# A change to a kernel

A Trainium2 kernel in raw Bass. Each change is traced through the code before it is run; then its result is given, and at the end why.

## The inputs

From the reference program:

~~~python
D_MODEL = 1024
BATCH = 1
SEQ = 128
DEPTH = 2
DEC_BATCH = 1
DEC_SEQ = 128
PAST_LEN = 128
GRID_W = 64
EPS = 1e-6
MIN_GATE = 1e-30
ROPE_BASE = 10000.0
Q_BLOCK = 128
H_DA = 8
DA_QK = 32
DA_V = 64
H_RET = 4
RET_DK = 64
RET_DV = 64
RET_CHUNK = 64
H_HG = 4
HG_DK = 64
HG_DV = 64
HG_CHUNK = 16
D_DA_QK = H_DA * 2 * DA_QK
D_DA_V = H_DA * DA_V
D_RET_QK = H_RET * RET_DK
D_RET_V = H_RET * RET_DV
D_HG_K = H_HG * HG_DK
D_HG_V = H_HG * HG_DV
IN_SPLITS = (D_DA_QK, D_DA_QK, D_DA_V,
             D_RET_QK, D_RET_QK, D_RET_V, D_RET_V,
             D_HG_K, D_HG_K, D_HG_K, D_HG_V, D_HG_V)
D_IN = 2 * D_DA_QK + D_DA_V + 2 * D_RET_QK + 2 * D_RET_V + 3 * D_HG_K + 2 * D_HG_V
D_MIX = D_DA_V + D_RET_V + D_HG_V
N_EXPERTS = 16
N_GROUPS = 4
EXPERTS_PER_GROUP = 4
TOP_K = 2
D_EXPERT = 512
MASKED_SCORE = -2.0
kernel_name = "hybrid_diffusion_prefix_step"
~~~

The reference program's inputs, by name, type and shape:

~~~text
x_prompt: float32 [1, 128, 1024]
x_sample: float32 [1, 128, 1024]
cache_k: float32 [1, 2, 128, 8, 2, 32]
cache_v: float32 [1, 2, 128, 8, 64]
state_ret: float32 [1, 2, 2, 4, 64, 64]
state_hgrn: float32 [1, 2, 2, 4, 64, 64]
c: float32 [1, 1024]
c_ctx: float32 [1024]
w_in: float32 [2, 1024, 3840]
w_out: float32 [2, 1024, 1024]
w_ada: float32 [2, 1024, 6144]
b_ada: float32 [2, 6144]
norm_mix: float32 [2, 1024]
norm_ffn: float32 [2, 1024]
da_qnorm: float32 [2, 32]
da_knorm: float32 [2, 32]
da_lambda: float32 [2, 4, 32]
da_subln: float32 [2, 64]
ret_decay: float32 [2, 2, 4]
ret_norm: float32 [2, 64]
hg_lb: float32 [2, 256]
hg_norm: float32 [2, 64]
w_router: float32 [1024, 16]
router_bias: float32 [16]
w_gate: float32 [2, 16, 1024, 512]
w_up: float32 [2, 16, 1024, 512]
w_down: float32 [2, 16, 512, 1024]
~~~

## The kernel

This version passes the check below. Parts that the changes do not touch are left out, as marked.

~~~python
import itertools
import math
from contextlib import ExitStack
import numpy as np
import concourse.bass as bass
from concourse import mybir
from concourse.alu_op_type import AluOpType as ALU
P = 128
D = 1024
KC = D // P
L = 2
NG = 2
D_IN = 3840
NH, DQ, DV = 8, 32, 64
HR, DR = 4, 64
NE, DE = 16, 512
KE = DE // P
SLOTS = 64
EPS = 1e-6
NLV = 7
N_ROW = 392
# ... lines 22 to 29 stand in the diff
BLK = 512
FAR = 1024.0
# ... lines 32 to 41 stand in the diff
LN_LOW = 2.0 ** -60
GRID_W = 64
def host_constants():
# ... lines 45 to 68 left out
    c["slot"] = np.tile(np.arange(SLOTS)[None], (P, 1))
# ... lines 70 to 79 left out
        self.count, self.found, self.where, self.turn = {}, {}, "start", 0
# ... lines 81 to 102 left out
class Counts:
    def __init__(self, led, sem):
        self.led, self.sem, self.l, self.t = led, sem, 0, 0
        self.cum = {0: 0}
        self.last = None
# ... lines 108 to 116 left out
    def before(self, sem, l=None):
        return self.value(sem, f"L{self.l if l is None else l}", 0)
    def of(self, *label, l=None):
        return self.sem(self.find(label, l)[0])
    def at(self, *label, l=None):
        return self.value(*self.find(label, l))
    def makes(self, *label):
        self.last = (label[0], *self.led.made(label[0], label))
        return self.sem(label[0])
    def last_value(self):
        return self.value(*self.last)
    def claim(self, b):
        where, n = self.led.made(f"bank{b}_claim")
        t = self.led.totals
        for w in SECTIONS:
            t[(f"bank{b}_free", w)] = t.get((f"bank{b}_full", w), 0)
        return self.value(f"bank{b}_free", where, n - 1)
    def fills(self, b, *label):
        self.led.made(f"bank{b}_full", label)
        return self.sem(f"bank{b}_full")
    def freed(self, read, *label):
        sem, where, n = self.find(read)
        sem = sem.replace("_full", "_free")
        if label:
            self.led.found[((where, self.led.turn) if where[0] == "T" else where, *label)] = (sem, where, n)
        self.last = (sem, where, n)
        return self.sem(sem)
# ... lines 144 to 151 left out
def build(nc, io, known, final=False):
# ... lines 153 to 155 left out
    led = Ledger(known)
    led.final = final
    ap = io["ap"]
    v = nc.vector
    with ExitStack() as ctx:
        sems = {}
        def S(name):
            if name not in sems:
                sems[name] = ctx.enter_context(nc.semaphore(name))
            return sems[name]
        def sb(name, *shape):
            return ctx.enter_context(nc.sbuf_tensor(name, [P, *shape], f32))
        ps = ctx.enter_context(nc.psum_tensor("ps", [P, 8, BLK], f32))
# ... lines 169 to 172 left out
        hnT = sb("hnT", KC, NG * P)
        modX, modG = sb("modX", BLK), sb("modG", BLK)
        modTs = sb("modT", L, 4, KC, NG)
        C = {}
# ... lines 177 to 187 left out
        epsc = sb("epsc", 1)
# ... lines 189 to 200 left out
        wrt, rbias = C["wrt"].rearrange("p (k e) -> p k e", k=KC), C["rbias"]
# ... lines 202 to 208 left out
        stat = sb("stat", NG, 64)
        sq, t1, nsq = sb("sq", D), sb("t1", D), sb("nsq", BLK)
        xy = sb("xy", 2, HR, NG * P)
        X, Y = xy[:, 0], xy[:, 1]
# ... lines 213 to 239 left out
        seat, seatG, picked_token, seatT1 = (by_group(pf[:, 4 * D + i * NG * P:4 * D + (i + 1) * NG * P]) for i in range(4))
        seatT = (by_group(part(modX, 0, NG * P)), seatT1, by_group(part(modX, NG * P, NG * P)))
        gathered_rows = (sq[:].rearrange("p (k q) -> p k q", k=KC), t1[:].rearrange("p (k q) -> p k q", k=KC))
        rows = xs[:].rearrange("p g (k q) -> p g k q", k=KC)
        gbuf1 = xy[:].rearrange("p a h t -> p a (h t)")
# ... lines 245 to 257 left out
        def tok(g):
            return slice(g * P, (g + 1) * P)
# ... lines 260 to 270 left out
            return 0 if g == 0 else 1 - p
        gates_out = ap["gates"]
        rows_out = [ap[f"token_rows{l}"] for l in range(L)]
# ... lines 274 to 283 stand in the diff
        def count_of_rounds(e, i):
            e.sem_inc(S("rounds_seen"), 1)
            return e.value_load(roundsi[0:1, one(i)], min_val=0, max_val=4 * L)
        @block.sync
        def _(sp):
# ... lines 289 to 291 left out
            for s in range(N_SLOTS):
                sp.sem_inc(c.makes(f"slot{s}_used"), 1)
            def load(dst_cols, src, s=None):
# ... lines 295 to 301 left out
                sp.wait_ge(S(f"slot{s}_used"), c.value(f"slot{s}_used", where, n - 1))
                sp.dma_start(dst_cols(s), src).then_inc(S(f"slot{s}_loaded"), 16)
            def load_ada(l, what, k):
                wide = lambda s: ring[:, s:s + 1].rearrange("p o k n -> p o (k n)").rearrange("p o (v n) -> p o v n", v=2)
                a, b = ADA[what]
                load(wide, w_ada[:, one(l), k, a:b + 1:b - a])
            for l in range(L):
# ... lines 309 to 312 left out
                def first_loads(*labels, slots):
                    for label in labels:
                        sp.wait_ge(c.of(*label), c.at(*label))
                        sp.sem_inc(S("homes_seen"), 1)
                    led.where = f"T{l}"
                    for s in slots:
                        load(flat_slot, experts[0, TURN_ORDER[l].index(s)], s)
                        led.made(f"slot{s}_load", n=TURNS - 1)
                    led.where = f"L{l}"
                def keep(home, *labels):
                    for label in labels:
                        sp.wait_ge(c.of(*label), c.at(*label))
                        sp.sem_inc(S("homes_seen"), 1)
                    sp.dma_start(kept[home], experts[KEPT.index(home), TURN_LOADS - 1]).then_inc(S(f"{home}_kept"), 16)
# ... lines 327 to 330 left out
                if l:
                    for home in ("wT", "e1"):
                        sp.wait_ge(S(f"{home}_spent"), c.cum[l])
                        sp.sem_inc(S("homes_seen"), 1)
                for (name, col, n), behind in zip(IN_BLOCKS, ADA_BEHIND[l]):
# ... lines 336 to 342 left out
                    for step in itertools.islice(steps, behind):
                        load_ada(*step)
                keep("fa", ("hkd",))
                for step in steps:
                    load_ada(*step)
                for half in range(2):
                    for r in range(2):
# ... lines 350 to 373 stand in the diff
                until = sp.alloc_register(f"blocks_until{l}")
                with sp.Fori(TURNS * c.cum[l] + 1 if l else 1, until) as r:
                    nth = sp.snap(r % TURNS)
                    for at, s in enumerate(TURN_ORDER[l]):
                        sp.wait_ge(S(f"slot{s}_used"), led.value(f"slot{s}_used", f"T{l}", 0, c.cum, 0) + r)
                        sp.dma_start(flat_slot(s), experts[bass.ds(nth, 1), at].rearrange("i p m -> p (i m)")).then_inc(S(f"slot{s}_loaded"), 16)
# ... lines 380 to 384 left out
        def _(pe):
# ... lines 386 to 391 left out
            def pay(ins):
                if owed:
                    s = owed.pop(0)
                    ins.then_inc(S(f"{s}_spent" if s in KEPT else f"slot{s}_used"), 1)
                return ins
            def slot(s=None):
                if s is None:
                    s = n_slots[0] % RING
                    n_slots[0] += 1
                pe.wait_ge(S(f"slot{s}_loaded"), c.loads(s))
                return s
            def sweep(out, lhs, rhs, n, free_group=False):
                for k in range(n):
                    last = mm(out, lhs(k), rhs(k), start=(k == 0), stop=(k == n - 1), skip_group_check=free_group)
                    if k < n - 1:
                        pay(last)
                return last
            def step_pattern(i, d):
                return C["tri"][:, (2 * i + d) * P:(2 * i + d + 1) * P]
            def bank_of_transposes(label, sources, b=None):
                if b is None:
                    b = (0, 3)[n_tr[0] % 2]
                    n_tr[0] += 1
                pe.wait_ge(S(f"bank{b}_free"), c.claim(b))
                for i, src in enumerate(sources):
                    last = nc.tensor.transpose(ps[:, b, i * P:(i + 1) * P], src, C["ident"][:])
                    if i < len(sources) - 1:
                        pay(last)
                last.then_inc(c.fills(b, *label), 1)
            def transposed(stage, rows, g, banks=(None, None)):
                pe.wait_ge(c.of(rows, g), c.at(rows, g))
                xv = xs[:, g].rearrange("p (k q) -> p k q", k=KC)
                for h in range(2):
                    bank_of_transposes((stage + "T", g, h), [xv[:, 4 * h + k, :] for k in range(4)], banks[h])
            def stream_zeros(b, n):
                for _ in range(n):
                    mm(ps[:, b, :], zeros[:, 0:P], zeros[:, 0:BLK], start=True, stop=True, skip_group_check=True)
# ... lines 429 to 433 left out
            def normalized_group(stage, factors, g, ahead=None, first=None):
                xv = xs[:, g].rearrange("p (k q) -> p k q", k=KC)
                for h in range(2):
                    b = claim_for_norm() if h or first is None else first
                    if not h and ahead is not None:
                        ahead(b)
                    pe.wait_ge(c.of(factors, g, h), c.at(factors, g, h))
                    for k in range(KH):
                        last = nc.tensor.transpose(ps[:, b, k * P:(k + 1) * P], xv[:, KH * h + k, :], C["ident"][:])
                        if k < KH - 1:
                            pay(last)
                    last.then_inc(c.fills(b, stage + "T", g, h), 1)
            def copied_group(stage, g):
                for h in range(2):
                    pe.wait_ge(c.of(stage + "S", g, h), c.at(stage + "S", g, h))
            for b in range(8):
                pe.sem_inc(c.makes(f"bank{b}_free"), 1)
            pe.wait_ge(c.of("silT"), c.at("silT"))
            ada_done = [0, 0]
            def ada_step(l, what, k):
                b = 1
                if k == 0:
                    pe.wait_ge(S(f"bank{b}_free"), c.claim(b))
# ... lines 457 to 463 left out
                if k == KC - 1:
                    last.then_inc(c.fills(b, "ada", l, what), 1)
# ... lines 466 to 470 left out
            for l in range(L):
# ... lines 472 to 474 left out
                def modulation_by_feature(l, norm, b=0):
                    pe.wait_ge(c.of("modX", l, norm), c.at("modX", l, norm))
                    pe.wait_ge(S(f"bank{b}_free"), c.claim(b))
                    for k in range(KH):
                        last = nc.tensor.transpose(ps[:, b, k * P:(k + 1) * P], modX[:, k * P:(k + 1) * P], C["ident"][:])
                        if k < KH - 1:
                            pay(last)
# ... lines 482 to 491 stand in the diff
                    for step in EARLY[0:5]:
                        ada_step(*step)
                        stream_zeros(b, 3)
                    pe.wait_ge(c.of("begin_dma"), c.at("begin_dma"))
                    normalized_group("hn1", "xn1", 0, first=b)
                    normalized_group("hn1", "xn1", 1)
# ... lines 498 to 502 left out
                def wait_for_input(g, half):
# ... lines 504 to 506 left out
                def next_bank():
                    b = next(turn_of_banks)
                    pe.wait_ge(S(f"bank{b}_free"), c.claim(b))
                    return b
                def by_head(name, p, ss):
# ... lines 512 to 520 left out
                    last.then_inc(c.fills(b, "projP", name, p), 1)
# ... lines 522 to 608 left out
                def end_state(i, name, vals):
                    b = 2
                    pe.wait_ge(S(f"bank{b}_free"), c.claim(b))
                    pe.wait_ge(c.of(name + "kdS"), c.at(name + "kdS"))
                    for h in range(HR):
                        last = mm(ps[:, b, h * DR:(h + 1) * DR], kd[:, i, h, :], proj[:, 0, vals + h * DR:vals + (h + 1) * DR], start=True, stop=True)
                    last.then_inc(c.fills(b, name + "state"), 1)
# ... lines 616 to 758 left out
                bank_of_transposes(("rkd",), [rkT[:, hp, tok(0)] for hp in range(2)], next(turn_of_banks))
                b = by_token("s", 1, 0, ss)
                ret_values(0)
                by_token("s", 1, 1, ss, b)
                ada_behind("s")
                da_values(1, 1)
# ... lines 765 to 814 stand in the diff
                mm(ps[:, 2, NE:2 * NE], C["ones"][:], picked[:, 0], start=False, stop=True, skip_group_check=True)
                for g in range(NG):
                    last = mm(ps[:, 2, 2 * NE:3 * NE], C["ones"][:], picked[:, g], start=(g == 0), stop=(g == 1), skip_group_check=True)
                last.then_inc(c.fills(2, "ahead"), 1)
                for g in range(NG):
# ... lines 820 to 826 stand in the diff
                c.cum[l + 1] = count_of_rounds(pe, l + 1)
                with pe.Fori(c.cum[l], c.cum[l + 1]) as r:
                    c.t = r
                    led.where = f"T{l}"
                    led.found[((led.where, 0), "seat", 0)] = ("seat", led.where, 0)
                    def gather():
                        led.turn = 0
                        pe.wait_ge(c.of("seat", 0), c.at("seat", 0))
                        for half in range(2):
                            pe.wait_ge(S(f"bank{half}_free"), c.claim(half))
# ... lines 837 to 841 left out
                            last.then_inc(c.fills(half, "xT", half), 1)
# ... lines 843 to 853 left out
                    def gathered_half(t, half):
                        led.turn = t
                        pe.wait_ge(c.of("gathered"), c.at("gathered"))
                        bank_of_transposes(("xT", half), [gathered_rows[t % 2][:, KH * half + k, :] for k in range(KH)], half)
                    def seats_turned(t, b, at=0):
                        led.turn = t
# ... lines 860 to 873 stand in the diff
                                    for e, s in enumerate(pair):
                                        last = mm(ps[64 * e:64 * e + 64, 2 + i, :], xT[:, KH * half + k, 64 * e:64 * e + 64], by_k(s, BLK)[:, k, :], start=(half == 0 and k == 0), stop=(half == 1 and k == KH - 1), skip_group_check=True)
                                        if k == KH - 1 and not (half and e):
                                            last.then_inc(S(f"slot{s}_used"), 1)
                                        elif not (half and e and k == KH - 1):
                                            pay(last)
                            owed.append(pair[1])
                            last.then_inc(c.fills(2 + i, "gu", i), 1)
# ... lines 882 to 892 left out
                        for h in range(2):
                            pe.wait_ge(S(f"bank{2 + h}_free"), c.claim(2 + h))
# ... lines 895 to 928 left out
        def _(dve):
# ... lines 930 to 932 left out
            step = ["dve_step"]
            def st(ins, *label):
                ins.then_inc(c.makes(*(label or (step[0],))), 1)
                dve.wait_ge(S(c.last[0]), c.last_value())
# ... lines 937 to 954 left out
            for l in range(L):
# ... lines 956 to 958 left out
                def normed(stage, g):
                    dve.wait_ge(c.of(stage + "r", g), c.at(stage + "r", g))
                    for h in range(2):
                        half = slice(h * BLK, (h + 1) * BLK)
                        st(ts(xs[:, g, half], x[:, g, half], stat[:, g, 2:3], None, ALU.mult), stage, g, h)
# ... lines 964 to 977 left out
                def shifted(stage, a, halves):
                    dve.wait_ge(c.of("modS", l, a, l=l - (a == 0)), c.at("modS", l, a, l=l - (a == 0)))
                    for g, h in halves:
                        dve.wait_ge(c.of(stage + "T", g, h), c.at(stage + "T", g, h))
                        b = c.bank(stage + "T", g, h)
                        for k in range(4):
                            kc = 4 * h + k
                            ins = ts(hnT[:, kc, tok(g)], ps[:, b, k * P:(k + 1) * P], modT[:, 2 * a + 1, kc, one(g)], modT[:, 2 * a, kc, one(g)], ALU.mult, ALU.add)
                        ins.then_inc(c.freed((stage + "T", g, h), stage + "S", g, h), 1)
                        dve.wait_ge(S(c.last[0]), c.last_value())
# ... lines 988 to 1043 left out
                def gates(p):
# ... lines 1045 to 1052 left out
                    for hl in range(2):
                        h = 2 * p + hl
                        for d, to in enumerate((X, Y)):
                            q = slice(64 * d, 64 * d + 64)
                            lab = ("hk", p) if (hl and d) else ()
# ... lines 1058 to 1107 left out
                def level(g, lv):
# ... lines 1109 to 1111 left out
                    keep = half_blocks(X[:, :, tok(g)], lv, 0)
# ... lines 1113 to 1115 left out
                    for r in range(2):
# ... lines 1117 to 1119 left out
                        lab = ("hA", g, lv) if r else ()
# ... lines 1121 to 1134 left out
                def normed_maps(g):
# ... lines 1136 to 1138 left out
                    for r in range(2):
                        lab = ("qkn", g) if (not g and r) else ()
# ... lines 1141 to 1185 left out
                def differences(g, p):
# ... lines 1187 to 1193 left out
                    for hd in range(n // 2):
# ... lines 1195 to 1197 left out
                        lab = ("wP", g, p) if hd == n // 2 - 1 else ()
                        st(stt(out=first, in0=second, scalar=inv[:, i0 + 1:i0 + 2], in1=first, op0=ALU.mult, op1=ALU.add), *lab)
                def ret_decayed(g):
                    for hl in range(2):
                        dve.wait_ge(c.of("rS", g, hl), c.at("rS", g, hl))
                        pick = lambda a: a.rearrange("p (hp hl) t -> p hl hp t", hl=2)[:, hl]
                        lab = ("rA", g) if hl else ()
# ... lines 1205 to 1260 left out
                tt(kd[:, 0].rearrange("p h (r d) -> p h r d", r=2), ps[:, c.bank("rkd"), 0:256].rearrange("p (h o d) -> p h o d", h=HR, o=1).broadcast_to([P, HR, 2, DR]), decend[:].rearrange("p h (r o) -> p h r o", o=1).broadcast_to([P, HR, 2, DR]), ALU.mult).then_inc(c.freed(("rkd",), "rkdS"), 1)
                dve.wait_ge(S(c.last[0]), c.last_value())
# ... lines 1263 to 1265 left out
                def mixed_columns(g):
                    dve.wait_ge(c.of("mixT", g, 0), c.at("mixT", g, 0))
                    v.tensor_copy(hnT[:, 0:KH, tok(g)], ps[:, c.bank("mixT", g, 0)].rearrange("p (k t) -> p k t", k=KH)).then_inc(c.freed(("mixT", g, 0), "mixS", g, 0), 1)
                    dve.wait_ge(S(c.last[0]), c.last_value())
                da_norm(1, 1)
# ... lines 1271 to 1290 stand in the diff
                st(ts(rt[:, 3], rt[:, 3], 1.0, None, ALU.add))
                st(v.reciprocal(sc, rt[:, 3]))
                st(tt(sel, sc, rbias[:].rearrange("p (o e) -> p o e", o=1).broadcast_to([P, NG, NE]), ALU.add))
# ... lines 1294 to 1323 left out
                red(need[:, 0:1], ps[:, 2, 2 * NE:3 * NE], ALU.max).then_inc(c.freed(("ahead",)), 1)
# ... lines 1325 to 1334 left out
                def gated_seats(t, to, *label):
                    for g in range(NG):
                        for e in range(2):
                            at = 2 * t + e
                            lab = label if g and e else ()
# ... lines 1340 to 1365 left out
                    v.tensor_copy(seatT[1], by_group(both[:, NG * P:2 * NG * P])).then_inc(c.freed(("seatT",), "seatTs"), 1)
# ... lines 1367 to 1388 left out
                            v.tensor_copy(seatT[(t + 2) % 3], by_group(ps[:, 1, 0:NG * P])).then_inc(c.freed(("seatT",), "seatTs"), 1)
# ... lines 1390 to 1405 left out
        def _(acte):
            c = Counts(led, S)
            led.where = "start"
            def st(ins, *label):
                ins.then_inc(c.makes(*(label or (step[0],))), 1)
                acte.wait_ge(S(c.last[0]), c.last_value())
            act_ = nc.scalar.activation
            step = ["act_step"]
            def ex_(out, in_, scale=1.0, **k):
                return act_(out, in_, AF.Exp, scale=scale, **k)
# ... lines 1416 to 1419 left out
            def evac(read, out, *label, fn=None):
# ... lines 1421 to 1423 left out
                (nc.scalar.copy(out, src) if fn is None else fn(src)).then_inc(c.freed(read, *label), 1)
                acte.wait_ge(S(c.last[0]), c.last_value())
            nc.scalar.preload_act_table_set("natural_log_exp_and_others")
            for name in ("stored", "mixed", "x2"):
                acte.sem_inc(c.makes(name), 1)
            acte.wait_ge(c.of("cond_dma"), c.at("cond_dma"))
            acte.wait_ge(c.of("eps"), c.at("eps"))
            st(ex_(sile[:].rearrange("p g k -> p (g k)"), condT[:].rearrange("p g k -> p (g k)"), -1.0), "sile", 0)
            led.found[(led.where, "sile")] = led.found[(led.where, "sile", 0)]
            acte.wait_ge(c.of("begin_dma"), c.at("begin_dma"))
            for l in range(L):
                c.l = l
                led.where = f"L{l}"
# ... lines 1437 to 1450 stand in the diff
                squares("xn1")
                acte.wait_ge(S("stored"), c.before("stored"))
                if l:
                    acte.wait_ge(S("stored_state"), c.before("stored_state"))
# ... lines 1455 to 1458 left out
                def shifted(stage, a):
                    acte.wait_ge(c.of("modS", l, a, l=l - (a == 0)), c.at("modS", l, a, l=l - (a == 0)))
                    for h in (1,):
                        acte.wait_ge(c.of(stage + "T", 1, h), c.at(stage + "T", 1, h))
                        b = c.bank(stage + "T", 1, h)
                        for k in range(4):
                            kc = 4 * h + k
                            ins = act_(hnT[:, kc, P:2 * P], ps[:, b, k * P:(k + 1) * P], AF.Identity, bias=modT[:, 2 * a, kc, 1:2], scale=modT[:, 2 * a + 1, kc, 1:2])
                        ins.then_inc(c.freed((stage + "T", 1, h), stage + "S", 1, h), 1)
                        acte.wait_ge(S(c.last[0]), c.last_value())
# ... lines 1469 to 1483 left out
                def gate_rows(l):
                    if l:
                        acte.wait_ge(c.of("gates_out", l=0), c.at("gates_out", l=0))
                    evac(("ada", l, "g"), modG[:], "gate_rows", l)
                def layer_constants():
# ... lines 1489 to 1498 left out
                    for d in range(2):
                        for h in range(HR):
                            lab = ("decT", 0) if (d and h == HR - 1) else ()
# ... lines 1502 to 1529 left out
                def exponentials(g, p):
# ... lines 1531 to 1533 left out
                    for j in range(4):
# ... lines 1535 to 1537 left out
                        lab = ("expd", g, p) if j == 3 else ()
                        ins.then_inc(c.freed(("score", g, p, j), *lab), 1)
                        acte.wait_ge(S(c.last[0]), c.last_value())
# ... lines 1541 to 1544 left out
                def end_state(i, name):
                    evac((name + "state",), None, name + "stateS", fn=lambda src: nc.scalar.copy(stout[:, i].rearrange("p h e -> p (h e)"), src[:, 0:256]))
# ... lines 1547 to 1551 left out
                for p in range(2):
                    acte.wait_ge(c.of("zc", p), c.at("zc", p))
                    st(ex_(e2[:, p], e2[:, p], -1.0), "ze", p)
                acte.wait_ge(c.of("projP", "q"), c.at("projP", "q"))
                acte.wait_ge(c.of("hk", 0), c.at("hk", 0))
                st(ex_(e2[:, 0], ps[:, c.bank("projP", "q")], -1.0), "qe", 0)
# ... lines 1558 to 1565 stand in the diff
                    rstd(g, slice(32, 64), DQ, ("qkr", g))
                evac_block("i")
                swish("gg", "i", T_GG)
# ... lines 1569 to 1594 left out
                squares_ended(HR, 24, "ro", 1)
                if not l:
                    modulation(l + 1, "x", 0)
# ... lines 1598 to 1613 stand in the diff
                with acte.Fori(c.cum[l], c.cum[l + 1]) as r:
                    c.t = r
                    led.where = f"T{l}"
                    step[0] = "act_turn"
# ... lines 1618 to 1634 left out
            for g, name in enumerate(("o_yp", "o_ys")):
                acte.wait_ge(S("x2a"), NG * (L - 1) + g + 1)
                acte.wait_ge(S("x2"), 1 + NG * (L - 1) + g + 1)
# ... lines 1638 to 1641 left out
        def _(pool):
# ... lines 1643 to 1651 left out
            def put(ins, *label):
                ins.then_inc(c.makes(*label), 1)
                pool.wait_ge(S(c.last[0]), c.last_value())
            def gate_rows(l, a, buf, name):
                for g in range(NG):
                    pool.dma_start(buf[:, g, :], gates_out[l, a, g:g + 1].broadcast_to([P, D])).then_inc(S(name), 16)
                led.made(name, (name,), 16 * NG)
            def rows_of_turns(l):
                c.l, led.where = l, f"L{l}"
# ... lines 1661 to 1667 stand in the diff
                for i in range(2):
                    put(g_.memset(gathered_rows[i].rearrange("p k q -> p (k q)"), 0.0), "no_rows", i)
                pool.wait_ge(S("rounds"), l + 2)
                c.cum[l + 1] = count_of_rounds(pool, l + 1)
                with pool.Fori(c.cum[l], c.cum[l + 1]) as r:
                    c.t = r
                    led.where = f"T{l}"
                    for t in range(1, TURNS):
                        led.turn = t
                        pool.wait_ge(c.of("rowno"), c.at("rowno"))
                        pool.sem_inc(S("rowno_seen"), 1)
# ... lines 1679 to 1685 stand in the diff
                c.l, led.where = l, f"A{l}"
                for g in range(NG):
                    pool.wait_ge(c.of("x2p", g, 0), c.at("x2p", g, 0))
                    put(g_.tensor_tensor(x[:, g, 0:BLK], x[:, g, 0:BLK], first_product[g], ALU.add), "x2a", g)
            for l in range(L):
                if l:
                    rows_of_turns(l - 1)
                    for home in ("kc", "es"):
                        pool.wait_ge(S(f"{home}_spent"), c.cum[l])
                        pool.sem_inc(S("homes_free"), 1)
# ... lines 1696 to 1715 left out
                pool.sem_inc(c.makes("hT", 0), 1)
# ... lines 1717 to 1722 left out
                for lv in range(NLV):
                    b = 1 << lv
                    for g in range(NG):
                        for r in range(2):
                            pool.wait_ge(c.of("hS", g, lv, r), c.at("hS", g, lv, r))
# ... lines 1728 to 1734 stand in the diff
                        pool.dma_start(modG[row:row + NG, :], ap["b_ada"][one(l), (2 + 3 * a) * D + h * BLK:(2 + 3 * a) * D + (h + 1) * BLK].broadcast_to([NG, BLK]), accum_op=ALU.add).then_inc(S("bias"), 16)
                led.made("bias", ("bias",), 64)
                pool.wait_ge(c.of("bias"), c.at("bias"))
# ... lines 1738 to 1743 left out
                for g in range(NG):
                    pool.wait_ge(c.of("hM", g), c.at("hM", g))
                    pool.sem_inc(S("homes_free"), 1)
# ... lines 1747 to 1807 left out
~~~

## The check

Each version is built for the chip and then run in the instruction-level simulator with its race detector on. The run must end, and the outputs must be finite and agree with the reference within bounds. A version can fail by a data race, a semaphore race, a deadlock, NaN or inf, wrong values, a read of memory that it has not written, or a refusal by the build. The simulator fills memory that was never written with NaN and refuses most reads of bytes that still belong to an earlier tile. The race detector takes semaphore waits and drains, with what follows from them, as order. Queue order serves between TensorE's matmuls and transposes, except in the row-tile case below; on another engine it does not order a compute instruction's write after an earlier compute instruction's read, whatever the distance. It also counts as data races, when nothing orders them, two engines on one PSUM bank and 32-partition quadrant, reads included; two matmuls from different row tiles of one tiling mode into one bank and quadrant; and two Pool instructions in which different Q7 cores both read or both write the same 16 partitions, the cores being counted from each operand's start partition. A wait on an engine's compute instruction covers its earlier compute instructions. Most reads of SBUF or PSUM bytes last written under another tensor's name are refused, padding included.

## Change 1, to the kernel above

~~~diff
--- before.py
+++ after.py
@@ -22,8 +22,8 @@
 RING = 8
 N_SLOTS = 13
 HOME = {"eP": 8, "wT": 9, "qc": 10, "ra": 11, "kd": 12}
-TURN_ORDER = ((10, 11, 12, 0, 1, 2, 3, 4, 5, 6, 7),
-              (10, 2, 3, 4, 5, 11, 12, 6, 7, 0, 1))
+TURN_ORDER = ((10, 2, 3, 4, 5, 11, 12, 6, 7, 0, 1),
+              (10, 4, 5, 6, 7, 11, 12, 0, 1, 2, 3))
 KEPT = ("e0", "kc", "es", "wT", "e1", "hn", "xy", "fa")
 TURN_LOADS = 12
 KH = KC // 2
@@ -32,10 +32,9 @@
 IN_BLOCKS = (("f", 2816, 512), ("q", 2560, 256), ("a", 0, 512), ("b", 512, 512),
              ("i", 3328, 512), ("r", 1536, 512), ("v", 1024, 512), ("s", 2048, 512))
 IN_AT = {name: sum(n for _, _, n in IN_BLOCKS[:i]) for i, (name, _, _) in enumerate(IN_BLOCKS)}
-ADA_BEHIND = ((2, 3, 3, 3, 3, 2, 4, 4), (0, 0, 2, 1, 1, 0, 0, 0))
-GATES_AHEAD = 4
-AT_CHANGE = 4
-FIRST_SLOT = (6, 0)
+ADA_BEHIND = ((2, 3, 3, 3, 3, 2, 4, 4), (0, 0, 3, 3, 3, 2, 0, 0))
+AT_CHANGE = 5
+FIRST_SLOT = (0, 2)
 T_Q, T_K, T_V, T_RV, T_RG, T_GI, T_GG = 0, 512, 1024, 1536, 1792, 2048, 2304
 T_OF = {"a": T_Q, "b": T_K, "v": T_V, "s": T_RV, "i": T_GI}
 N_TOK = 2560
@@ -274,10 +273,9 @@
         w_ada = ap["w_ada"].rearrange("l (p k) (v n) -> p l k v n", k=KC, n=D)
         ADA = {"x": (0, 1), "g": (2, 5), "y": (3, 4)}
         EARLY = [(0, "x", k) for k in range(KC)]
-        LATER = [[(0, "g", k) for k in range(KC)] + [(0, "y", k) for k in range(KC)] + [(1, "x", k) for k in range(KC)] + [(1, "g", k) for k in range(GATES_AHEAD)],
-                 [(1, "y", k) for k in range(AT_CHANGE, KC)]]
-        IN_CHANGE = [(1, "y", k) for k in range(AT_CHANGE)]
-        IN_ROUTER = [(1, "g", k) for k in range(GATES_AHEAD, KC)]
+        IN_CHANGE = [(1, "g", k) for k in range(AT_CHANGE)]
+        LATER = [[(0, "g", k) for k in range(KC)] + [(0, "y", k) for k in range(KC)] + [(1, "x", k) for k in range(KC)],
+                 [(1, "g", k) for k in range(AT_CHANGE, KC)] + [(1, "y", k) for k in range(KC)]]
         block = ctx.enter_context(nc.Block())
         def one(i):
             return slice(i, i + 1)
@@ -350,24 +348,14 @@
                         load(flat_slot, ap["w_out"][l, half, r])
                 first_loads(("score", 1, 1, 3), slots=(HOME["qc"],))
                 keep("e1", ("wPT", 1, 0, 1))
-                if l:
-                    first_loads(slots=(2, 3, 4, 5))
+                first_loads(slots=TURN_ORDER[l][1:5])
                 keep("e0", ("wPT", 1, 1, 1))
                 keep("wT", ("dao", 1, 1))
                 first_loads(("ro", 1), slots=(HOME["ra"], HOME["kd"]))
-                if l + 1 < L:
-                    for step in IN_ROUTER:
-                        load_ada(*step)
-                    first_loads(slots=(0, 1))
-                    keep("xy", ("x1", 1))
-                    first_loads(slots=(2, 3))
-                    keep("kc", ("hstate",))
-                    first_loads(slots=(4, 5, 6, 7))
-                else:
-                    first_loads(slots=(6, 7))
-                    keep("xy", ("x1", 1))
-                    first_loads(slots=(0, 1))
-                    keep("kc", ("hstate",))
+                first_loads(slots=TURN_ORDER[l][7:9])
+                keep("xy", ("x1", 1))
+                first_loads(slots=TURN_ORDER[l][9:])
+                keep("kc", ("hstate",))
                 keep("hn", ("rows", 1, 1))
                 keep("es", ("mixed", 0), ("mixed", 1), ("stored",), ("stored_state",))
                 led.where = f"T{l}"
@@ -482,10 +470,6 @@
                     last.then_inc(c.fills(b, "modT", l, norm), 1)
                 def at_change(b):
                     for step in IN_CHANGE:
-                        ada_step(*step)
-                in_router = iter(IN_ROUTER if l + 1 < L else [])
-                def next_layers(n):
-                    for step in itertools.islice(in_router, n):
                         ada_step(*step)
                 if l == 0:
                     b = claim_for_norm()
@@ -765,50 +749,49 @@
                 ret_values(1)
                 transposed("mix", "mixed", 0, (6, 7))
                 ada_steps(len(LATER[l]))
-                def out_of(n, g, ss):
+                def out_of(n, g):
+                    ss = out_slots[n // 2]
                     b = 4 + 2 * (n % 2) + g
                     pe.wait_ge(S(f"bank{b}_free"), c.claim(b))
                     last = sweep(ps[:, b, 0:256], lambda k: hnT[:, k, tok(g)], lambda k: by_k(ss[k // KH], BLK)[:, k % KH, 256 * (n % 2):256 * (n % 2 + 1)], KC)
                     last.then_inc(c.fills(b, "out", n, g), 1)
                     if g and n % 2:
                         owed.extend(ss)
-                for n in range(4):
-                    if not n % 2:
-                        ss = [slot(), slot()]
-                    if not n:
-                        copied_group("mix", 0)
-                    out_of(n, 0, ss)
-                    if not n:
-                        transposed("mix", "mixed", 1)
-                        end_state(0, "r", T_RV)
-                        copied_group("mix", 1)
-                    out_of(n, 1, ss)
+                out_slots = [[slot(), slot()]]
+                copied_group("mix", 0)
+                out_of(0, 0)
+                out_of(1, 0)
+                transposed("mix", "mixed", 1)
+                end_state(0, "r", T_RV)
+                out_slots.append([slot(), slot()])
+                out_of(2, 0)
+                out_of(3, 0)
+                copied_group("mix", 1)
+                out_of(0, 1)
+                out_of(1, 1)
                 normalized_group("hn2", "xn2", 0)
                 end_state(1, "h", T_GI)
-                if l + 1 < L:
-                    normalized_group("hn2", "xn2", 1, lambda b: next_layers(2))
-                else:
-                    normalized_group("hn2", "xn2", 1, lambda b: stream_zeros(b, 5))
+                out_of(2, 1)
+                out_of(3, 1)
+                def scores(g):
+                    copied_group("hn2", g)
+                    return sweep(ps[:, 2, g * NE:(g + 1) * NE], lambda k: hnT[:, k, tok(g)], lambda k: wrt[:, k, :], KC)
+                pe.wait_ge(S("bank2_free"), c.claim(2))
+                scores(0)
+                normalized_group("hn2", "xn2", 1, lambda b: stream_zeros(b, 9))
                 for b in range(4, 8):
                     pe.wait_ge(S(f"bank{b}_free"), c.claim(b))
                     mm(ps[:, b, :], zeros[:, 0:P], zeros[:, 0:BLK], start=True, stop=False, skip_group_check=True)
-                pe.wait_ge(S("bank2_free"), c.claim(2))
-                for g in range(NG):
-                    if g:
-                        next_layers(1)
-                    copied_group("hn2", g)
-                    last = sweep(ps[:, 2, g * NE:(g + 1) * NE], lambda k: hnT[:, k, tok(g)], lambda k: wrt[:, k, :], KC)
-                last.then_inc(c.fills(2, "router"), 1)
+                scores(1).then_inc(c.fills(2, "router"), 1)
                 def row_bank(g, h):
                     bank_of_transposes(("rows", g, h), [hnT[:, 4 * h + k, g * P:(g + 1) * P] for k in range(4)])
                 for h in range(2):
                     for g in range(NG):
                         row_bank(g, h)
                 if l + 1 < L:
-                    next_layers(KC)
                     modulation_by_feature(l + 1, 0, 3)
                 pe.wait_ge(S("bank2_free"), c.claim(2))
-                stream_zeros(2, 9 if l else 5)
+                stream_zeros(2, 9 if l else 7)
                 pe.wait_ge(c.of("picks", 0), c.at("picks", 0))
                 picked = rt[:, 13]
                 mm(ps[:, 2, 0:NG * NE], step_pattern(1, 1), picked.rearrange("p g e -> p (g e)"), start=True, stop=False, skip_group_check=True)
@@ -820,7 +803,7 @@
                     for h in range(2):
                         pe.wait_ge(c.of("rowsS", g, h), c.at("rowsS", g, h))
                 pe.wait_ge(S("bank0_free"), c.claim(0))
-                stream_zeros(0, 5 if l else 3)
+                stream_zeros(0, 5)
                 mm(ps[:, 0, :], zeros[:, 0:P], zeros[:, 0:BLK], start=True, stop=True).then_inc(c.fills(0, "idle"), 1)
                 mm(ps[:, 0, :], zeros[:, 0:P], zeros[:, 0:BLK], start=True, stop=True).then_inc(S("bank0_free"), 1)
                 pe.wait_ge(S("rounds"), l + 2)
@@ -860,14 +843,16 @@
                         pe.wait_ge(c.of("seatG", 0), c.at("seatG", 0))
                         bank_of_transposes(("seatT",), [seatG[:, g, :] for g in range(NG)], b)
                     gather()
-                    led.turn = 1
-                    pe.wait_ge(c.of("seatG", 0), c.at("seatG", 0))
-                    bank_of_transposes(("seatT",), [a[:, g, :] for a in (seatG, picked_token) for g in range(NG)], 3)
                     for t in range(TURNS):
                         led.turn = t
                         for i in range(2):
                             pe.wait_ge(S(f"bank{2 + i}_free"), c.claim(2 + i))
                             for half in range(2):
+                                if not t and not i and half:
+                                    led.turn = 1
+                                    pe.wait_ge(c.of("seatG", 0), c.at("seatG", 0))
+                                    bank_of_transposes(("seatT",), [a[:, g, :] for a in (seatG, picked_token) for g in range(NG)], 1)
+                                    led.turn = t
                                 pair = [turn_slot(t, 4 * i + 2 * half + e) for e in range(2)]
                                 pe.wait_ge(c.of("xTs", half), c.at("xTs", half))
                                 for k in range(KH):
@@ -1271,20 +1256,25 @@
                 mixed_columns(0)
                 gated_norm("ro", rnorm, 1, 24, 512, T_RG, "mixed", 1)
                 mixed_columns(1)
+                def first_residual(n, g):
+                    sl = slice(n * 256, (n + 1) * 256)
+                    dve.wait_ge(c.of("gate1"), c.at("gate1"))
+                    dve.wait_ge(c.of("out", n, g), c.at("out", n, g))
+                    tt(t1[:, 0:256], ps[:, 4 + 2 * (n % 2) + g, 0:256], gbuf1[:, g, sl], ALU.mult).then_inc(c.freed(("out", n, g)), 1)
+                    dve.wait_ge(S(c.last[0]), c.last_value())
+                    lab = ("x1", g) if n == 3 else ("x1_begun", g) if n == 2 else ()
+                    st(tt(x[:, g, sl], x[:, g, sl], t1[:, 0:256], ALU.add), *lab)
                 for n in range(4):
-                    for g in range(NG):
-                        sl = slice(n * 256, (n + 1) * 256)
-                        if n == 3 and g:
-                            normed("xn2", 0)
-                        dve.wait_ge(c.of("gate1"), c.at("gate1"))
-                        dve.wait_ge(c.of("out", n, g), c.at("out", n, g))
-                        tt(t1[:, 0:256], ps[:, 4 + 2 * (n % 2) + g, 0:256], gbuf1[:, g, sl], ALU.mult).then_inc(c.freed(("out", n, g)), 1)
-                        dve.wait_ge(S(c.last[0]), c.last_value())
-                        lab = ("x1", g) if n == 3 else ()
-                        st(tt(x[:, g, sl], x[:, g, sl], t1[:, 0:256], ALU.add), *lab)
+                    first_residual(n, 0)
+                first_residual(0, 1)
+                normed("xn2", 0)
+                first_residual(1, 1)
                 shifted("hn2", 1, ((0, 0),))
+                first_residual(2, 1)
+                shifted("hn2", 1, ((0, 1),))
+                first_residual(3, 1)
                 normed("xn2", 1)
-                shifted("hn2", 1, ((0, 1), (1, 0)))
+                shifted("hn2", 1, ((1, 0),))
                 G4 = lambda a: a.rearrange("p g (q e) -> p g q e", e=4)
                 dve.wait_ge(c.of("rexp"), c.at("rexp"))
                 sc, sel = rt[:, 1], rt[:, 2]
@@ -1437,14 +1427,20 @@
                 modT = modTs[:, l]
                 def squares(stage):
                     for g in range(NG):
-                        if stage == "xn1":
-                            acte.wait_ge(S("x2"), c.before("x2") - (NG - 1 - g if l else 0))
-                            if l:
-                                acte.wait_ge(S("x2a"), c.before("x2a") - (NG - 1 - g))
-                        else:
-                            acte.wait_ge(c.of("x1", g), c.at("x1", g))
+                        acte.wait_ge(S("x2"), c.before("x2") - (NG - 1 - g if l else 0))
+                        if l:
+                            acte.wait_ge(S("x2a"), c.before("x2a") - (NG - 1 - g))
                         st(act_(sq[:], x[:, g], AF.Square, accum_out=stat[:, g, 2:3]))
                         rstd(g, slice(2, 3), D, (stage + "r", g))
+                def squares_in_parts(g):
+                    most = 3 * D // 4
+                    acte.wait_ge(c.of("x1_begun", g), c.at("x1_begun", g))
+                    st(act_(sq[:, 0:most], x[:, g, 0:most], AF.Square, accum_out=stat[:, g, 3:4]))
+                    st(act_(stat[:, g, 3:4], stat[:, g, 3:4], AF.Identity, bias=epsc[:, 0:1], scale=1.0 / D))
+                    acte.wait_ge(c.of("x1", g), c.at("x1", g))
+                    st(act_(sq[:, most:D], x[:, g, most:D], AF.Square, accum_out=stat[:, g, 2:3]))
+                    st(act_(stat[:, g, 2:3], stat[:, g, 2:3], AF.Ln, bias=stat[:, g, 3:4], scale=1.0 / D))
+                    st(ex_(stat[:, g, 2:3], stat[:, g, 2:3], -0.5), "xn2r", g)
                 def store(dst, src, name="stored"):
                     acte.dma_start(dst, src).then_inc(S(name), 16)
                     led.made(name, (name,), 16)
@@ -1558,8 +1554,7 @@
                 led.found[(led.where, "qe")] = led.found[(led.where, "qe", 0)]
                 layer_constants()
                 evac_block("a")
-                if l == 0:
-                    gate_rows(0)
+                gate_rows(l)
                 evac_block("b")
                 for g in range(NG):
                     acte.wait_ge(c.of("qkm", g), c.at("qkm", g))
@@ -1598,16 +1593,15 @@
                 mixed_columns(1)
                 end_state(0, "r")
                 store_state(0, "o_ret")
-                squares("xn2")
+                squares_in_parts(0)
                 end_state(1, "h")
+                squares_in_parts(1)
                 shifted("hn2", 1)
                 evac(("router",), None, "rexp", fn=lambda src: ex_(rt[:, 3].rearrange("p g e -> p (g e)"), src[:, 0:NG * NE], -1.0))
                 acte.wait_ge(c.of("stored"), c.at("stored"))
                 for h in range(2):
                     for g in range(NG):
                         evac(("rows", g, h), xs[:, g, h * BLK:(h + 1) * BLK], "rowsS", g, h)
-                if l + 1 < L:
-                    gate_rows(l + 1)
                 store_state(1, "o_hg", "stored_state")
                 acte.wait_ge(S("rounds"), l + 2)
                 c.cum[l + 1] = count_of_rounds(acte, l + 1)
@@ -1661,7 +1655,7 @@
                 for g in range(NG):
                     for h in range(2):
                         pool.wait_ge(c.of("rowsS", g, h), c.at("rowsS", g, h))
-                    pool.sem_inc(S("rows_seen"), 1)
+                        pool.sem_inc(S("rows_seen"), 1)
                     pool.dma_start(rows_out[l][g * P:(g + 1) * P], xs[:, g]).then_inc(S("rows_out"), 16)
                 led.made("rows_out", ("rows_out",), 16 * NG)
                 pool.wait_ge(c.of("rows_out"), c.at("rows_out"))
@@ -1679,7 +1673,7 @@
                         pool.indirect_dma_start(out=gathered_rows[t % 2].rearrange("p k q -> p (k q)"), out_offset=None, in_=rows_out[l][:], in_offset=bass.IndirectOffsetOnAxis(ap=rowno[t % 2][:], axis=0), bounds_check=NG * P - 1, oob_is_err=False).then_inc(S(f"gathered{t % 2}"), 16)
                         led.made(f"gathered{t % 2}", ("gathered",), 16)
                 led.where = f"A{l}"
-                pool.wait_ge(S("e0_spent"), c.cum[l + 1])
+                pool.wait_ge(S("xy_spent"), c.cum[l + 1])
                 pool.sem_inc(S("homes_free"), 1)
                 gate_rows(l, 1, gbuf2, "gate2")
             def second_residual(l):
@@ -1728,7 +1722,8 @@
                         keep = half_blocks(Y[:, :, tok(g)], lv, 1)
                         other = block_products(lv)[:, :, g].rearrange("p h (n z o) -> p h n z o", z=2, o=1)[:, :, :, 0]
                         put(g_.tensor_tensor(keep, keep, other.broadcast_to([P, HR, P // (2 * b), b]), ALU.mult), "hY", g, lv + 1)
-                pool.wait_ge(c.of("gate_rows", l, l=0), c.at("gate_rows", l, l=0))
+                pool.wait_ge(c.of("gate_rows", l), c.at("gate_rows", l))
+                pool.sem_inc(S("gate_rows_seen"), 1)
                 for a in range(2):
                     for h in range(2):
                         row = 32 * (2 * a + h)
~~~

### Trace

1. Hunks in order.
 - Constants: `TURN_ORDER`, `ADA_BEHIND`, `AT_CHANGE`, `FIRST_SLOT` (ring slots 0-7).
 - `LATER`/`IN_CHANGE`: layer 1's "g" replaces "y" at the change; `IN_ROUTER` goes (PSUM bank 1).
 - sync: one order of `first_loads`/`keep` for both layers.
 - PE: `next_layers` goes; `out_of` is reordered (banks 4-7); router scores are split (bank 2); filler counts change.
 - PE turn: the double `seatT` bank moves from 3 to 1, into turn 0.
 - DVE: `first_residual`, new semaphore `x1_begun`, reordered `normed`/`shifted`.
 - ACT: `squares_in_parts` (`sq`, `stat` columns 2 and 3); `gate_rows(l)` in each layer.
 - Pool: `rows_seen` per half, `xy_spent` for `e0_spent`, `gate_rows` label of layer l, `gate_rows_seen`.

2. Ring arithmetic. A slot is KH*BLK = 2048 floats, so an ada step takes one and a 512-wide input block two. Seven blocks of two slots make 14. Do the constants fit 14?
 - Passing layer 0: 6+8+14+28 = 56, so w_out sits in 0-3 and `IN_ROUTER` in 4-7.
 - Passing layer 1: 0+4+14+4 = 22, so w_out sits in 6,7,0,1.
 - Both match the old load order, so 14 is right and `FIRST_SLOT` is the layer's starting slot.
 - New layer 0: 0+8+14+24 = 46, w_out in 6,7,0,1, leaving 2-5 free: `TURN_ORDER[0][1:5]` = 2,3,4,5, [7:9] = 6,7, [9:] = 0,1.
 - New layer 1: 2+5+14+11 = 32, w_out in 0-3: [1:5] = 4-7, [7:9] = 0,1, [9:] = 2,3.
 All agree.

3. `ADA_BEHIND` sums: layer 0 is 24 = 8+8+8; layer 1 is 3+3+3+2 = 11 = 3+8. In layer 1 "g" 5-7 follow block "a", and "y" takes 3+3+2 behind b, i, r. Layer 0 has 2+3+3 of "g" by "a" and the same "y" schedule, so the completion points coincide.

4. Bank 1 in layer 1. "y" k=0 behind "b" waits `c.claim(b)`. Who frees "g"? ACT runs `gate_rows(l)` directly after `evac_block("a")`, waiting for layer 0's `gates_out`, long issued. PE finishes "g" behind "a" before the claim. The partial group opened at the change closes behind "a"; the old "y" group stayed open in the same bank until behind "i". No new overlap and no cycle. The label is now made in L{l}, matching Pool's `c.of("gate_rows", l)`. Pool's bias accumulate into `modG` still follows that wait.

5. Sync order for deadlock. `first_loads(slots=TURN_ORDER[l][1:5])` waits for slots used before w_out. In layer 0 these are the four "x" steps behind "s", done before `da_values(1, 1)`. w_out is issued earlier, so PE needs nothing behind this wait until the turns. Slots [7:9] wait for `owed.extend(ss)` after `out_of(1, 1)`, and [9:] for `out_of(3, 1)`; both are paid by later PE instructions.

6. PE/DVE/ACT cycle around the output projection.
 - `out_of(2, 0)` claims bank 4, freed by `first_residual(0, 0)`, which follows `mixed_columns(1)`; PE issued the group 1 "mix" transposes before it.
 - `out_of(2, 1)` claims bank 5, freed by `first_residual(0, 1)`, before `normed("xn2", 0)`.
 - `normed` 0 needs `xn2r` 0, which needs `x1` 0 from `out_of(3, 0)`, issued earlier.
 - DVE's `shifted` (0,0) needs hn2T 0 0, issued before `out_of(2, 1)`.
 - `out_of(3, 1)` claims bank 7, freed by `first_residual(1, 1)`, before that `shifted`.
 - `end_state(1, "h")` needs bank 2 from ACT's `end_state(0, "r")`, which precedes `squares_in_parts(0)`.
 - `scores(0)` needs bank 2 from ACT's `end_state(1, "h")`, which waits only on work already issued.
 - `normalized_group` 1 needs `x1` 1, from `out_of(3, 1)`.
 The chain is acyclic.

7. `hnT` is overwritten earlier than before. Does `shifted("hn2", 1, ((0, 0),))` overwrite mix columns still being read? It writes tokens of group 0. Its wait on hn2T 0 0 names a PE transpose issued after all four `out_of(n, 0)`, and the Trainium skill's PSUM page says matmuls complete in program order. The remaining `out_of(2, 1)` and `out_of(3, 1)` read `tok(1)`. Group 1 is rewritten only after its own hn2T, issued after `out_of(3, 1)`. Disjoint or ordered.

8. Bank 2 scores. `scores(0)` is a complete group in columns 0-15; `scores(1)` starts with first_mm in 16-31. The skill's PSUM page says this clears written bits of the bank, not data, and group 0 accumulates no more. One claim, one fill, one ACT reader. Values hold.

9. `squares_in_parts`: most = 768. `x1_begun` g is made at n == 2, and DVE runs n = 0, 1, 2 of that g first, so columns 0-767 are final. DVE's n == 3 writes 768-1023 while ACT reads the rest: disjoint bytes. The second part waits for `x1` g. Arithmetic: column 3 becomes sum/1024 + EPS, then Ln(sum2/1024 + column 3), then exp(-0.5·): the reciprocal root of the whole mean. Each `st` waits before the next use. `epsc` is [P,1], written before ACT's "eps" wait. Identity, Square, Ln and Exp are all used with the one preloaded set already. Whether another norm keeps data in `stat` column 3 is in left-out lines; by `x1_begun` the "mixed" rows of both groups are finished, so DVE's gated norms are past.

10. `t1[:, 0:256]` belongs to DVE, each use followed by a wait. `sq` is written by ACT at `x1_begun`, one residual earlier than before; the DVE work between touches only `t1`, `x` and PSUM. `keep("xy", ("x1", 1))`: `first_residual(3, 1)` is the last read of `gbuf1`, so the wait covers all eight.

11. Turn: `seatT` to bank 1. Gather claims banks 0 and 1; bank 2's half 0 runs; then `seatT` claims bank 1, which needs xT half 1 evacuated. Four 128-column transposes fill 512 floats, one bank. The open group in bank 2 is a different bank with `skip_group_check`. `led.turn = t` is restored before `c.at("xTs", half)`. DVE frees through `c.freed(("seatT",))`, which follows the label. Two questions stay: whether `both` follows the label's bank, and whether xT is evacuated ahead of the `seatT` copy. Their lines are left out, and no printed line contradicts either.

12. Pool. `KEPT` has one home per turn: e0 in turn 0, xy in turn 6 of 8. `xy_spent` at `c.cum[l + 1]` is paid on a later PE instruction than `e0_spent` of the same round, so PE's earlier reads are covered. It is stronger, and Pool has finished its gathers before it, so no cycle. The `rows_seen` and `gate_rows_seen` increments have no printed waiter.

13. Weighing: the riskiest new accesses are group 0's `hnT` rewrite, closed by the hn2T wait after `out_of(3, 0)`, and the bank 1 `seatT` move, resting partly on left-out lines. Slot numbers, ada sums and bank claims agree by count. No printed line yields a fault; the forecast is a pass, the remaining doubt lying in the turn's hidden evacuation code.

Verdict before the run: it passes the check (chance of passing: 77 in 100).

### Result

The version passed the check. It also gave the right result on a Trainium2 chip.

## Why change 1 passed

A near version deadlocked:

~~~text
DeadlockException: Deadlock detected!
simulate(): machine quiescent with 39 timeline(s) still parked — deadlock:
  core 0 I-1521: parked on SemWait { wait: SyncWait { sync_type: semaphore, id: 151, ant_name: Some("bank4_free"), wait_mode: sem_ge_imm, wait_value: Some(14), wait_reg: None }, receive_overhead_ns: 29 }
  core 0 I-208: parked on SemWait { wait: SyncWait { sync_type: semaphore, id: 100, ant_name: Some("slot0_used"), wait_mode: sem_ge_imm, wait_value: Some(8), wait_reg: None }, receive_overhead_ns: 0 }
[cut]
~~~

From that version to this one (the hunks that bear on the fault; 15 others are left out):

~~~diff
--- before.py
+++ after.py
@@ -778,8 +762,8 @@
                 out_of(0, 0)
                 out_of(1, 0)
+                transposed("mix", "mixed", 1)
+                end_state(0, "r", T_RV)
                 out_slots.append([slot(), slot()])
                 out_of(2, 0)
-                transposed("mix", "mixed", 1)
-                end_state(0, "r", T_RV)
                 out_of(3, 0)
                 copied_group("mix", 1)
~~~

The place most easily broken is the output projection, where PE now runs four `out_of(n, 0)` before any group 1 projection. `out_of(2, 0)` claims bank 4, which `out_of(0, 0)` filled. DVE frees it in `first_residual(0, 0)`, but only after `mixed_columns(1)`, which waits for mixT of group 1. PE must therefore issue `transposed("mix", "mixed", 1)` before `out_of(2, 0)`, and this version does.

The near version had it after `out_of(2, 0)`: PE waited for bank 4, DVE for a transpose queued behind that wait. The message shows a waiter parked on `bank4_free` at 14, likely this claim; the printed lines do not allow 14 to be recounted.

The park on `slot0_used` at 8 likely follows. The near version's ring constants are not printed; if it keeps the first kernel's layer 0 offset of 6 and its load order, slot 0 gets one initial count and six uses, then w_out's use makes 8, and `first_loads(slots=(0, 1))` needs that use. PE pays it only after `out_of(1, 1)`.

The deciding rule comes from the code: each engine runs its own stream in order, so a wait must not depend on an instruction queued behind it.

The trace in hindsight. The forecast was right. Step 6 decided it: bank 4 is "freed by `first_residual(0, 0)`, which follows `mixed_columns(1)`; PE issued the group 1 "mix" transposes before it", exactly the order the near version lacked. The sums recount: 46 and 32 place w_out in 6,7,0,1 and 0-3; the ada sums are 24 and 11. One sentence of step 10 is false, without harm: between `x1_begun` and `x1` the DVE work does not touch "only `t1`, `x` and PSUM", because each residual also reads `gbuf1`, and for group 1 `shifted("hn2", 1, ((0, 1),))` runs there, reading `modT` and writing `hnT`; none of it touches `sq`, so the step's conclusion holds. Step 9 left `stat` column 3 open, and step 11 the hidden xT and `seatT` copies; the pass in the simulator and the right result on the chip settle these for this input. Step 2 rested on `FIRST_SLOT` lines left out.

To carry over. When matmuls that share PSUM banks are reordered, find for each repeated bank claim the reader that frees it, then everything that reader's engine waits on earlier in its stream, and check that the claiming engine issues none of it, nor anything it needs, behind the claim.
